# A change to a kernel

A Trainium2 kernel in Tile. Each change is traced through the code before it is run; then its result is given, and at the end why.

## The inputs

From the reference program:

~~~python
D_MODEL = 1024
BATCH = 1
SEQ = 256
DEPTH = 2
GRID_W = 64
MEM_LEN = 256
HEAD_DIM = 64
Q_BLOCK = 128
ROPE_THETA = 10000.0
LN_EPS = 1e-5
RMS_EPS = 1e-6
NA_HEADS = 4
NA_ROWS = 8
NA_COLS = 16
GQA_HEADS = 8
GQA_KV_HEADS = 2
GQA_GROUP = GQA_HEADS // GQA_KV_HEADS
MLA_HEADS = 4
MLA_Q_RANK = 256
MLA_KV_RANK = 128
MLA_NOPE = 64
MLA_ROPE = 32
MLA_V = 64
N_BRANCH = 3
A_WIDTH = NA_HEADS * HEAD_DIM
B_WIDTH = GQA_HEADS * HEAD_DIM
C_WIDTH = MLA_HEADS * MLA_V
IN_SPLITS = (A_WIDTH, A_WIDTH, A_WIDTH,
             B_WIDTH, GQA_KV_HEADS * HEAD_DIM, GQA_KV_HEADS * HEAD_DIM,
             MLA_Q_RANK, MLA_KV_RANK, MLA_ROPE,
             N_BRANCH * D_MODEL)
IN_COLS = sum(IN_SPLITS)
MEM_HEADS = 4
MEM_HEAD_DIM = D_MODEL // MEM_HEADS
D_FF = ((8 * D_MODEL // 3 + 127) // 128) * 128
N_EXPERTS = 8
TOP_K = 2
N_DENSE = (DEPTH + 1) // 2
N_MOE = DEPTH // 2
ALPHA = (2 * DEPTH) ** 0.25
BETA = (8 * DEPTH) ** -0.25
ATT_HEADS = D_MODEL // HEAD_DIM
MAX_REACH = 2048
def setup_inputs(seed=0):
    out = dict(first_inputs(seed))
    for name, value in second_inputs(seed + 1).items():
        if name != "x":
            out[name + "_2"] = value
    return out
def setup_inputs(seed=0):
    import zlib
    import numpy as np
    out = dict(_drawn_inputs(seed))
    spreads = {}
    factors = {'na_rpb': 2.83,
     'gqa_q_norm': 8.0,
     'gqa_k_norm': 8.0,
     'mla_q_norm': 4.377,
     'mla_kv_norm': 3.814,
     'ssm_a_re_2': 200.0,
     'ssm_glu_b_2': 8.0,
     'ssm_a_im_2': 30.76,
     'ssm_log_dt_2': 34.648,
     'ssm_b_re_2': 42.792,
     'ssm_b_im_2': 42.856,
     'ssm_c_re_2': 43.44,
     'ssm_c_im_2': 42.568}
    for name, (base, spread) in spreads.items():
        noise = np.random.default_rng([zlib.crc32(name.encode()), seed]).standard_normal(out[name].shape)
        drawn = base * np.exp(spread * noise) if base else spread * noise
        out[name] = jnp.asarray(drawn.astype(out[name].dtype))
    for name, factor in factors.items():
        out[name] = (out[name] * factor).astype(out[name].dtype)
    return out
~~~

## The kernel

This version passes the check below. Parts that the changes do not touch are left out, as marked.

~~~python
import math
from contextlib import ExitStack, contextmanager, nullcontext
import numpy as np
import concourse.bass as bass
import concourse.tile as tile
from concourse import mybir
from concourse.bass import ds, ts
F32 = mybir.dt.float32
F32R = mybir.dt.float32r
I32 = mybir.dt.int32
BF16 = mybir.dt.bfloat16
AF = mybir.ActivationFunctionType
ALU = mybir.AluOpType
AX = mybir.AxisListType
PSUM = bass.MemoryType.PSUM
P = 128
T = 256
D = 1024
DEPTH = 2
ALPHA = (2 * DEPTH) ** 0.25
LN_EPS = 1e-5
RMS_EPS = 1e-6
D_FF = 2816
NE = 8
NEG = -1e30
RAW, WHL, LNF = 6, 4, 2
QB = "naqk"
MSHARE, ESHARE, GSHARE = 0, 1, 2
OSHARE = 0
PGA = False
OPOOL = (1, 4)
SPARE = 0
BRO = (0, 1, 2)
SPW = 4
EO = True
V0, V1, V2, V3 = (0, 512), (512, 512), (512, 256), (768, 256)
START = (0, 1, 2, 3)
FILL = (((V0, V2), (V3,)), ((V0, V2), (V3,)), ((0, 1), (2, 3)))
GXW = 1
SP = (4, 4, 4, 6)
SSMAT = (1, 2, 3, 4, 5, 6, 7)
SSMC = (1, 4)
XR, RR = 4, 2
ER, EX, EL, EY = 3, 1, 5, 24
EARLY = ([(0, i) for i in range(4, 9)] + [(ER, i) for i in range(5)] + [(EL, 0), (EL, 1)],
         [(EX, 16), (EX, 17), (0, EY)])
def AFF(nc):
    return nc.gpsimd
def ROTE(nc):
    return nc.vector
def NRM(nc):
    return nc.vector
HT = 128
C_LNG, C_LNB = 0, 56
C_MQ, C_MKV = 112, 116
C_PRE = 118
C_PSC = 134
C_D, C_GB = 150, 154
C_N = 158
class Cat:
    def __init__(self, *xs):
        self.at = [(x, k) for x in xs for k in range(x[0].shape[1])]
    def __getitem__(self, i):
        return _CatPart(self, i)
class _CatPart:
    def __init__(self, cat, i):
        self.cat, self.i = cat, i
    def __getitem__(self, key):
        x, k = self.cat.at[key[1]]
        return x[self.i][(key[0], k) + tuple(key[2:])]
class Net:
    def __init__(self, ctx, tc, I):
        self.tc, self.nc, self.I = tc, tc.nc, I
        nc = self.nc
        E = ctx.enter_context
        self.const = E(tc.tile_pool(name="const", bufs=1))
        self.rawpool, self.rawat = E(tc.tile_pool(name="raw", bufs=RAW)), dict(tag="raw")
        self.wh = E(tc.tile_pool(name="wh", bufs=WHL))
        self.wl = E(tc.tile_pool(name="wl", bufs=WHL))
        self.keep = E(tc.tile_pool(name="keep", bufs=1))
        self.act = None
        self.sm = E(tc.tile_pool(name="sm", bufs=2))
        self.pm = E(tc.tile_pool(name="pm", bufs=3, space=PSUM))
        self.pt = E(tc.tile_pool(name="pt", bufs=2, space=PSUM))
        self.ready = {}
        self.due = []
        self.hold = None
        self.turn = self.share = self.spare = 0
        self.after = None
        self.step = None
        self.ring, self.ringat = None, -1
        self.cst = {}
        for n in ("ident", "pp"):
            t = self.const.tile(list(I[n].shape), F32, name=n)
# ... lines 95 to 99 left out
    def phase(self, name):
        with self.tc.tile_pool(name=name, bufs=1, reuse_waits="tile") as p:
            old, self.act = self.act, p
            yield p
            self.act = old
    def mmps(self, name="ps", tag="ps"):
        return self.pm.tile([P, 512], F32, tag=tag, name=name, bufs={"ps": 3, "sc": 2, "pv": 1}[tag])
    def tps(self, name="tp"):
        return self.pt.tile([P, 512], F32, tag="tp", name=name)
    def bcast(self, row, n, tag, bufs=1):
        t = self.keep.tile([P, n], F32, tag=tag, name=tag, bufs=bufs)
        self.rowload(t, row)
        return t
    def rsqrt(self, out, var, n, eps, scale=1.0):
        v = self.nc.vector
        ve = self.sm.tile([P, n], F32, tag="rs_v", name="rs_v", bufs=3)
        t = self.sm.tile([P, n], F32, tag="rs_t", name="rs_t", bufs=3)
        v.tensor_scalar(ve, var, scale, eps, op0=ALU.mult, op1=ALU.add)
        v.tensor_scalar(t.bitcast(I32), ve.bitcast(I32), 1, None, op0=ALU.arith_shift_right)
        v.tensor_scalar(out.bitcast(I32), t.bitcast(I32), -1, 0x5F375A86, op0=ALU.mult, op1=ALU.add)
        v.tensor_scalar(ve, ve, -0.5, None, op0=ALU.mult)
        for _ in range(3):
            if n == 1:
                v.tensor_scalar(t, out, out, ve, op0=ALU.mult, op1=ALU.mult)
                v.tensor_scalar(out, t, 1.5, out, op0=ALU.add, op1=ALU.mult)
            else:
                v.tensor_tensor(t, out, out, op=ALU.mult)
                v.tensor_tensor(t, t, ve, op=ALU.mult)
                v.scalar_tensor_tensor(out, t, 1.5, out, op0=ALU.add, op1=ALU.mult)
    def fetch(self, src, name="w"):
        k, n = src.shape
        raw = None
        if self.ring:
            self.ringat += 1
            raw = self.ring[self.ringat % len(self.ring)]()
        if raw is None:
            raw = self.rawpool.tile([P, k // P, n], F32, name=f"{name}_r", **self.rawat)
        else:
            raw = raw[:, :k // P, :n]
        self.fetched = self.nc.sync.dma_start(raw, src.rearrange("(k p) c -> p k c", p=P))
        return raw
    def wtile(self, src, name="w"):
        nc = self.nc
        k, n = src.shape
        kb = k // P
        raw = self.ready.pop((src.tensor.name, src.offset), None)
        if raw is None:
            raw = self.fetch(src, name)
        self.turn += 1
        sub = nc.vector
        after = None
        if self.spare or self.share and self.turn % self.share == 0:
            sub, after = nc.gpsimd, self.after if self.spare else None
            self.spare = max(0, self.spare - 1)
        if sub is nc.gpsimd and self.hold:
            self.hold[0] -= 1
            after = self.hold[1] if self.hold[0] < 0 else after
        queue = self.tc.issue_after(after.ins) if after else nullcontext()
        H = self.wh.tile([P, kb, n], F32R, tag="wh", name=f"{name}_h")
        L = self.wl.tile([P, kb, n], F32R, tag="wl", name=f"{name}_l")
        if isinstance(raw, list):
            parts = [(raw[a], a, a + 1) for a in range(kb)]
        else:
            step = max(1, 1024 // n)
            parts = [(raw[:, a:min(kb, a + step)], a, min(kb, a + step)) for a in range(0, kb, step)]
        for r, a, b in parts:
            nc.scalar.copy(H[:, a:b], r)
            with queue:
                sub.tensor_tensor(L[:, a:b], r, H[:, a:b].bitcast(F32), op=ALU.subtract)
        return H, L
    def split(self, src, H, L, scale=None):
        nc = self.nc
        if scale is None:
            ins = nc.scalar.copy(H, src)
            nc.vector.tensor_tensor(L, src, H.bitcast(F32), op=ALU.subtract)
        else:
            ins = nc.scalar.activation(H, src, AF.Copy, scale=scale)
            nc.vector.scalar_tensor_tensor(L, src, scale, H.bitcast(F32), op0=ALU.mult, op1=ALU.subtract)
        return ins
    def mm3(self, ps, sH, sL, mH, mL, first, last, skip=False):
        mm = self.nc.tensor.matmul
        mm(ps, sH, mH, start=first, stop=False, skip_group_check=skip)
        mm(ps, sL, mH, start=False, stop=False, skip_group_check=skip)
        mm(ps, sH, mL, start=False, stop=last, skip_group_check=skip)
    def xT(self, kb, tag, bufs=1):
        pool = self.act
        if tag == "x":
            pool, bufs = self.keep, 2
        H = pool.tile([P, kb, T], F32R, tag=tag + "h", name=tag + "h", bufs=bufs)
        L = pool.tile([P, kb, T], F32R, tag=tag + "l", name=tag + "l", bufs=bufs)
        return H, L
    def lin_tok(self, x, w, c0, n, evac, name="w", tag="ps", lag=False):
# ... lines 192 to 197 left out
        def go(h, a, H, L):
            for k in range(a, min(kb, a + 2)):
                self.mm3(ps[h][:, :n], xH[:, k, ts(h, P)], xL[:, k, ts(h, P)], H[:, k - a], L[:, k - a],
                         k == 0, k == kb - 1)
        for a in steps:
            H, L = self.wtile(w[a * P:min(kb, a + 2) * P, c0:c0 + n], name)
# ... lines 204 to 214 left out
    def lin_tok_pair(self, x, w, evac):
        for c in range(2):
            self.lin_tok(x, w, 512 * c, 512, evac(c), name="wpo", tag=("ps", "sc")[c], lag=(c == 1))
    def lin_feat(self, x, w, c0, n, evac, name="w", tag="ps"):
        for c in range(0, n, 2 * P):
            ps = self.mmps(tag=tag)
            self.feat_mm(x, w, c0 + c, [ps[:, ts(i, T)] for i in range(2)], name, bank=True)
            for i in range(2):
                evac(c // P + i, ps[:, ts(i, T)])
    def feat_mm(self, x, w, c0, outs, name="w", bank=False):
        n = len(outs) - 1
        kb = w.shape[0] // P
        for a in range(0, kb, 4):
            b = min(kb, a + 4)
            H, L = self.wtile(w[a * P:b * P, c0:c0 + P * len(outs)], name)
            for i, o in enumerate(outs):
                for k in range(a, b):
                    self.mm3(o, H[:, k - a, ts(i, P)], L[:, k - a, ts(i, P)], x[0][:, k], x[1][:, k],
                             k == 0 and not (bank and i), k == kb - 1 and not (bank and i < n), bank)
    def transpose_to(self, src, x, k0, half, nblk, gcol=None, bcol=None, scale=None):
        nc = self.nc
        xH, xL = x
        for a in range(0, nblk, 4):
            b = min(nblk, a + 4)
            tp = self.tps()
            for k in range(a, b):
                nc.tensor.transpose(tp[:, ts(k - a, P)], src[:, ts(k, P)], self.ident)
            dst = slice(k0 + a, k0 + b)
            hh, ll = xH[:, dst, ts(half, P)], xL[:, dst, ts(half, P)]
            src3 = tp[:, :(b - a) * P].rearrange("p (k t) -> p k t", t=P)
            if gcol is None:
                self.split(src3, hh, ll, scale)
            elif bcol is None:
                for k in range(a, b):
                    self.evacuated = self.split(src3[:, k - a], hh[:, k - a], ll[:, k - a], gcol[:, k:k + 1])
            else:
                for k in range(a, b):
                    g, o = gcol[:, k:k + 1], bcol[:, k:k + 1]
                    f = src3[:, k - a]
                    if a == 0:
                        nc.scalar.activation(f, f, AF.Identity, scale=g, bias=o)
                    else:
                        nc.vector.tensor_scalar(f, f, g, o, op0=ALU.mult, op1=ALU.add)
                self.evacuated = self.split(src3, hh, ll)
    def ln_sums(self, r, st):
        for c in range(2):
            self.nc.vector.bn_stats(st[:, c], r[:, ts(c, 512)])
    def ln_stats(self, r, st=None):
        v = self.nc.vector
        mv = self.sm.tile([P, 2], F32, tag="ln_mv", name="ln_mv")
        rs = self.sm.tile([P, 1], F32, tag="ln_rs", name="ln_rs")
        nb = self.sm.tile([P, 1], F32, tag="ln_nb", name="ln_nb")
        if st is None:
            st = self.sm.tile([P, 2, 6], F32, tag="ln_st", name="ln_st")
            self.ln_sums(r, st)
        v.bn_aggr(mv, st.rearrange("p a b -> p (a b)"))
        self.rsqrt(rs, mv[:, 1:2], 1, LN_EPS)
        v.tensor_scalar(nb, mv[:, 0:1], rs, -1.0, op0=ALU.mult, op1=ALU.mult)
        return mv[:, 0:1], rs, nb
    def ln_scale(self, r, rs, nb):
        for c in range(2):
            self.nc.scalar.activation(r[:, ts(c, 512)], r[:, ts(c, 512)], AF.Identity, scale=rs, bias=nb)
    def layer_norm(self, r, idx, half, x):
        _, rs, nb = self.ln_stats(r)
        self.ln_scale(r, rs, nb)
        self.transpose_to(r, x, 0, half, 8, self.pp[:, C_LNG + 8 * idx:], self.pp[:, C_LNB + 8 * idx:])
    def affine(self, rs, idx, hs):
        self.due.append((rs, idx, hs))
    def settle(self):
        for d in self.due:
            self.affine_now(*d)
        del self.due[:]
    def affine_now(self, rs, idx, hs):
        for c in range(2):
            sl = ts(c, 512)
            with self.tc.issue_after(self.fetched.ins):
                g = self.bcast(self.I["lng"][idx, sl], 512, "lngt")
                b = self.bcast(self.I["lnb"][idx, sl], 512, "lnbt")
            for r, h in zip(rs, hs):
                AFF(self.nc).tensor_tensor(h[:, sl], r[:, sl], g, op=ALU.mult)
                AFF(self.nc).tensor_tensor(h[:, sl], h[:, sl], b, op=ALU.add)
    def rowload(self, t, row):
        src = bass.AP(tensor=row.tensor, offset=row.offset, ap=[[0, P], [1, t.shape[-1]]])
        self.nc.sync.dma_start(t, src)
    def rtile(self):
        return self.keep.tile([P, D], F32, tag="rt", name="rt", bufs=2)
    def new_h(self):
        return [self.keep.tile([P, D], F32, tag=f"h{t}", name=f"h{t}", bufs=1) for t in range(2)]
    def embed(self):
        nc = self.nc
        self.h = self.new_h()
        x = self.xT(8, "x")
        rs = [self.rtile(), self.rtile()]
        for t in range(2):
            nc.sync.dma_start(rs[t], self.I["x"][ts(t, P), :])
            self.layer_norm(rs[t], 0, t, x)
        self.affine(rs, 0, self.h)
        return x
    def residual_sum(self, x, w, mid=None):
        r = [self.rtile(), self.rtile()]
        def evac(c):
            def f(t, ps):
                self.nc.vector.scalar_tensor_tensor(r[t][:, ts(c, 512)], self.h[t][:, ts(c, 512)], ALPHA, ps,
                                                    op0=ALU.mult, op1=ALU.add)
            return f
        for c in range(2):
            self.lin_tok(x, w, c * 512, 512, evac(c), name="wres", lag=(c == 1))
            if mid and c == 0:
                mid(r)
        return r
    def residual(self, x, w, idx):
        r = self.residual_sum(x, w)
        xo = self.xT(8, "x")
        for t in range(2):
            self.layer_norm(r[t], idx, t, xo)
        self.affine(r, idx, self.h)
        return xo
    def att_scores(self, heads):
        ps = [self.mmps("sc", "sc") for _ in heads]
        for t in range(2):
            for o, (q, k) in zip(ps, heads):
                self.nc.tensor.matmul(o[:, ts(t, T)], q[:, ts(t, P)], k, start=True, stop=True)
        return ps
    def att_probs(self, ps, scale, bias=None, pr=None):
        nc, v = self.nc, self.nc.vector
        if pr is None:
            pr = self.act.tile([P, 2, T], F32, tag="pr", name="pr", bufs=4)
        mx = self.sm.tile([P, 2], F32, tag="mx", name="mx", bufs=4)
        ng = self.sm.tile([P, 2], F32, tag="ng", name="ng", bufs=4)
        sm = self.sm.tile([P, 2], F32, tag="sm", name="sm", bufs=4)
        src = ps.rearrange("p (i k) -> p i k", k=T)
# ... lines 346 to 360 left out
    def att_pT(self, pr, parts=None):
        nc = self.nc
        tp = self.tps()
# ... lines 364 to 366 left out
        tp = tp.rearrange("p (k q) -> p k q", q=T)
        if parts:
            pT = [self.act.tile([P, 2, T], F32R, tag=n, name=n, bufs=4) for n in parts]
            self.split(tp, *pT)
        else:
            pT = self.act.tile([P, 2, T], F32, tag="pT", name="pT", bufs=4)
            nc.scalar.copy(pT, tp)
        return pT
    def att_pv(self, vs, pTs):
        ps = self.mmps("pv", "pv")
        for kb in range(2):
            for i in range(2):
                self.nc.tensor.matmul(ps[64 * i:64 * i + 64, :T], vs[i][kb], pTs[i][:, kb], start=kb == 0,
                                      stop=kb == 1, skip_group_check=True)
        return ps[:, :T]
    def rope(self, dst, src, cos, sin, half, tmp):
        v = self.nc.vector
        n = src.shape[1]
# ... lines 385 to 394 left out
    def load_tok(self, name, tag=None, pool=None):
        a = self.I[name]
        t = (pool or self.const).tile([P, 2, a.shape[1]], F32, name=name, tag=tag or name)
        self.nc.sync.dma_start(t, a.rearrange("(t p) c -> p t c", p=P))
        return t
    def hybrid(self, x, l):
        nc, v, act = self.nc, self.nc.vector, self.act
        I = self.I
# ... lines 403 to 408 left out
        gn = self.sm.tile([P, 2, 64], F32, tag="gqan", name="gqan", bufs=1)
# ... lines 410 to 412 left out
        z = [act.tile([P, 1440], F32, tag=f"z{t}", name=f"z{t}") for t in range(2)]
        def ev(c0, n):
            def f(t, ps):
                if n > 256:
                    nc.scalar.copy(z[t][:, c0:c0 + n // 2], ps[:, :n // 2])
                    nc.vector.tensor_copy(z[t][:, c0 + n // 2:c0 + n], ps[:, n // 2:])
                else:
                    nc.scalar.copy(z[t][:, c0:c0 + n], ps)
            return f
# ... lines 422 to 424 left out
        for t in range(2):
            cz = z[t][:, 1024:1408]
            ss = self.sm.tile([P, 2], F32, tag="css", name="css")
            rr = self.sm.tile([P, 2], F32, tag="crr", name="crr")
            sq = act.tile([P, 256], F32, tag="scrA", name="csq")
# ... lines 430 to 436 left out
        qkT = act.tile([P, 4, T], F32, tag="naqk", name="naqk")
        self.lin_feat(x, w, 0, 512, lambda b, ps: nc.scalar.mul(qkT[:, b], ps, 0.125 if b < 2 else 1.0), name="wna")
        qc = [act.tile([P, 4, 96], F32, tag=f"qc{t}", name=f"qc{t}") for t in range(2)]
        kc = [act.tile([P, 4, 96], F32, tag=f"kc{t}", name=f"kc{t}") for t in range(2)]
        vc = [act.tile([P, 4, 64], F32, tag=f"vc{t}", name=f"vc{t}") for t in range(2)]
        def ev_q(t, ps):
            nc.scalar.copy(qc[t], ps.rearrange("p (h d) -> p h d", d=96))
        def ev_kv(t, ps):
            p4 = ps.rearrange("p (h c d) -> p h c d", c=2, d=64)
            nc.scalar.copy(kc[t][:, :, :64], p4[:, :, 0])
            nc.vector.tensor_copy(vc[t], p4[:, :, 1])
        self.lin_tok((cx[0][:, :2], cx[1][:, :2]), I["mla_w_uq"][l], 0, 384, ev_q, name="wuq")
        self.lin_tok((cx[0][:, 2:], cx[1][:, 2:]), I["mla_w_ukv"][l], 0, 512, ev_kv, name="wukv")
        qcT = act.tile([96, 4, T], F32, tag="qcT", name="qcT")
        kcT = act.tile([96, 4, T], F32, tag="kcT", name="kcT")
        for t in range(2):
            tmp = act.tile([P, 2, 5, 16], F32, tag="scrC", name="ctmp")
# ... lines 454 to 465 left out
        def attend(pairs, y0, scale, bias=None):
            def finish(b, hs, pTs):
                o = self.att_pv([vv for _, _, vv in hs], pTs)
                self.split(o, yT[0][:, y0 + b], yT[1][:, y0 + b])
            for b, hs in enumerate(pairs):
# ... lines 471 to 474 left out
                for i, (q, k, _) in enumerate(hs):
                    pr = None
                    s = sc[i] if split else self.att_scores([(q, k)])[0]
                    if bias is not None:
                        pr = act.tile([P, 2, T], F32, tag="pr", name="nab", bufs=4)
# ... lines 480 to 482 left out
        def hv(f, h):
            return [f[t][:, h * 64:h * 64 + 64] for t in range(2)]
# ... lines 485 to 489 left out
        qb = act.tile([P, 4, T], F32, tag=QB, name="qb")
        kb = act.tile([P, T], F32, tag="kb", name="kb")
        for t in range(2):
            qk = z[t][:, 256:896].rearrange("p (h d) -> p h d", d=64)
            sq = act.tile([P, 10, 64], F32, tag="scrA", name="gsq")
            ss = self.sm.tile([P, 10], F32, tag="gss", name="gss")
            rr = self.sm.tile([P, 10], F32, tag="grr", name="grr")
# ... lines 497 to 503 left out
            tmp = act.tile([P, 2, 10, 32], F32, tag="scrC", name="gtmp")
# ... lines 505 to 512 left out
        def gq(h):
            r = slice(64 * (h // 4), 64 * (h // 4) + 64)
            return (qb[r, h % 4], kb[r], hv(zv, h // 4))
# ... lines 516 to 520 left out
        def gates(br, c):
            for t in range(2):
                gt[br, c, t] = act.tile([P, 512], F32, tag=f"gt{t}", name=f"gt{t}", bufs=3)
            self.lin_tok(x, w, 1952 + 1024 * br + 512 * c, 512,
                         lambda t, ps: nc.scalar.activation(gt[br, c, t], ps, AF.Tanh, scale=0.5), name="wg")
        def project(br, nm, k0, kn, c):
            def ev_p(t, ps):
                g, m = gt[br, c, t], mg[t][:, ts(c, 512)]
                if br == BRO[0]:
                    v.scalar_tensor_tensor(m, g, 1.0, ps, op0=ALU.add, op1=ALU.mult)
                else:
                    v.scalar_tensor_tensor(ps, g, 1.0, ps, op0=ALU.add, op1=ALU.mult)
                    v.tensor_tensor(m, m, ps, op=ALU.add)
            self.lin_tok((yT[0][:, k0:k0 + kn], yT[1][:, k0:k0 + kn]), I[nm][l], 512 * c, 512, ev_p, name="wp")
        branches = (("w_proj_a", 0, 2), ("w_proj_b", 2, 4), ("w_proj_c", 6, 2))
        todo = [(br, c) for br in BRO for c in range(2)]
        def more(n):
            for _ in range(n):
                if todo:
                    gates(*todo.pop(0))
# ... lines 541 to 553 left out
    def mem_x(self, tag):
        x = self.xT(8, tag)
        self.mem = self.act
        m = self.act.tile([P, 2, D], F32, tag="mraw", name="mraw")
        self.nc.sync.dma_start(m, self.I["mem"].rearrange("(t p) c -> p t c", p=P))
        for t in range(2):
            self.transpose_to(m[:, t], x, 0, t, 8)
        return x
    def memory_k(self, l, memx, part):
        if part == 0:
            self.km = [self.kvp.tile([P, 8, T], F32R, tag="km" + q, name="km" + q) for q in "hl"]
        k = self.km
        self.lin_feat(memx, self.I["mem_wkv"][l], 256 * part, 256,
                      lambda b, ps: self.split(ps, *(a[:, 2 * part + b] for a in k)), name="wmk")
    def memory_v(self, l, memx, c0, n):
        if c0 == 0:
            self.vm = [self.act.tile([P, 2, D], F32R, tag="vm" + q, name="vm" + q) for q in "hl"]
        vm = self.vm
        self.lin_tok(memx, self.I["mem_wkv"][l], D + c0, n,
                     lambda t, ps: self.split(ps, *(a[:, t, c0:c0 + n] for a in vm)), name="wmv")
    def fill(self, memx, l, items, spare=0):
        self.spare = spare
        for i in items:
            if isinstance(i, tuple):
                self.memory_v(l, memx, *i)
            else:
                self.memory_k(l, memx, i)
        self.spare = 0
    def memory_attention(self, x, l, memx):
        nc, act = self.nc, self.act
        I = self.I
        self.fill(memx, l, FILL[l][0], SP[0])
        q = [self.mem.tile([P, 8, T], F32R, tag="mraw", name="qmh"), act.tile([P, 8, T], F32R, tag="qml", name="qml")]
# ... lines 587 to 591 left out
            ps = self.mmps("sc", "sc")
# ... lines 593 to 607 left out
    def ffn(self, x, l):
# ... lines 609 to 611 left out
        for c in range(11):
# ... lines 613 to 615 left out
            for j, ps in enumerate(pss):
                s = self.sm.tile([P, T], F32, tag="sil", name="sil", bufs=2)
# ... lines 618 to 623 left out
    def moe_setup(self, idx):
        nc, v, act = self.nc, self.nc.vector, self.act
        for n in ("iota128", "upper", "ones", "tri"):
            a = self.I[n]
            self.cst[n] = act.tile(list(a.shape), F32, name=n, tag="ssio" if n == "upper" else n)
            nc.sync.dma_start(self.cst[n], a)
        for n in ("upper", "ones"):
            self.cst[n + "16"] = act.tile([P, P], BF16, name=n + "16")
            v.tensor_copy(self.cst[n + "16"], self.cst[n])
        rr = act.tile([P, 8, NE], F32, tag="rtr", name="rtr")
        nc.sync.dma_start(rr, self.I["moe_router"][0].rearrange("(k p) e -> p k e", p=P))
        self.rgb = act.tile([P, 8, 2, NE], F32, tag="rgb", name="rgb")
# ... lines 636 to 642 left out
        self.rsum = act.tile([P, 2, NE], F32, tag="rsum", name="rsum")
        v.tensor_copy(self.rsum, ps[:, :2 * NE].rearrange("p (i e) -> p i e", e=NE))
    def prefetch(self, part):
        nc, act = self.nc, self.act
        if part == 0:
            hid = [act.tile([P, 22, P], F32, tag=t, name="early") for t in ("ehh", "ehl")]
# ... lines 649 to 651 left out
            t = self.rotp.tile([P, 4, 1024], F32, tag="rot", name="early")
            room += [t[:, i] for i in range(4)] + [self.rotp.tile([P, 1024], F32, tag="ssck", name="early")]
            room += [[self.keep.tile([P, 512], F32, tag=n, name="early") for n in ("lngt", "lnbt")]]
            room += [[self.sm.tile([P, 512], F32, tag="lnf", name="early", bufs=LNF) for _ in range(2)]]
        else:
            room = [act.tile([P, 1024], F32, tag=f"xg{q}", name="early", bufs=3) for q in "hl"]
            room += [[act.tile([P, 512], F32, tag=f"y{q}", name="early") for q in "hl"]]
        at = [(c + d, a) for c in range(0, 2560, 512) for d in (0, D_FF) for a in range(0, 8, 2)]
# ... lines 660 to 670 left out
    def logits(self, r, c):
        nc = self.nc
        if c == 0:
            self.lgps = [self.mmps("lg", "sc") for t in range(2)]
            self.rf = [self.act.tile([P, 8, P], F32, tag="xgh", name="rf", bufs=3) for t in range(2)]
# ... lines 676 to 688 left out
    def route(self, r):
# ... lines 690 to 692 left out
        def small(name, s=sh):
            return act.tile(s, F32, tag=name, name=name)
# ... lines 695 to 697 left out
        for t in range(2):
            rs, nb = self.stats[t]
            c = self.sm.tile([P, NE], F32, tag="rlc", name="rlc")
            v.scalar_tensor_tensor(c, self.rsum[:, 0], nb, self.rsum[:, 1], op0=ALU.mult, op1=ALU.add)
            v.scalar_tensor_tensor(lg[:, t], self.lgps[t][:, :NE], rs, c, op0=ALU.mult, op1=ALU.add)
        cmp, rank = (act.tile([P, 512], F32, tag="es", name=n, bufs=2) for n in ("rcmp", "rrank"))
        cmp = cmp[:, :4 * NE * NE].rearrange("p (t e i f) -> p t e i f", t=2, e=NE, i=2)
        s4 = [P, 2, NE, NE]
        other, own = lg.unsqueeze(2).to_broadcast(s4), lg.unsqueeze(3).to_broadcast(s4)
# ... lines 707 to 712 left out
        m16 = act.tile(sh, BF16, tag="rmask16", name="rmask16")
# ... lines 714 to 717 left out
        up, on = self.cst["upper16"], self.cst["ones16"]
# ... lines 719 to 726 left out
        self.cmax = act.tile([P, 1], I32, tag="rcmi", name="rcmi")
        v.tensor_copy(self.cmax, cm)
        self.lg = lg
    def gates(self):
# ... lines 731 to 733 left out
        mx = act.tile([P, 2], F32, tag="rmx", name="rmx")
        self.gate = act.tile(sh, F32, tag="rgate", name="rgate")
# ... lines 736 to 742 left out
    def pick(self, pos, e0):
        pt = self.act.tile([P, 2, 2, P], F32R, tag="ptm", name="ptm", bufs=2)
        for i in range(2):
            for t in range(2):
                ins = self.nc.vector.tensor_scalar(
                    pt[:, t, i], self.cst["iota128"], pos[:, t, e0 + i:e0 + i + 1], self.mask[:, t, e0 + i:e0 + i + 1],
                    op0=ALU.is_equal, op1=ALU.mult)
        return pt, ins
    def experts(self, acc, base, pairs):
# ... lines 752 to 754 left out
        if base:
            pos = act.tile([P, 2, NE], F32, tag="rpos2", name="rpos2")
            v.tensor_scalar(pos, self.pos, -float(base), None, op0=ALU.add)
        for e0 in pairs:
# ... lines 759 to 762 left out
            xg = [[act.tile([P, 8, P], F32R, tag=f"xg{q}", name=f"xg{q}", bufs=3) for q in "hl"] for i in range(2)]
# ... lines 764 to 777 left out
    def expert(self, e, xg, pt, acc, first):
# ... lines 779 to 781 left out
        tp = self.tps("pT")
# ... lines 783 to 787 left out
        ps_ = act.tile([P, 2, P], F32R, tag="pslot", name="pslot", bufs=2)
        nc.scalar.copy(ps_, tp[:, :256].rearrange("p (t s) -> p t s", s=P))
        gs = self.sm.tile([P, 1], F32, tag="gslot", name="gslot", bufs=2)
        v.tensor_copy(gs, tp[:, 256:257])
        hid = [act.tile([P, 22, P], F32R, tag=f"eh{q}", name=f"eh{q}") for q in "hl"]
        for c in range(6):
            n = min(512, D_FF - 512 * c)
            pa, pg = self.mmps("ea"), self.mmps("eg", "sc")
            for ps, c0 in ((pa, 512 * c), (pg, D_FF + 512 * c)):
                for a in range(0, 8, 2):
                    H, L = self.wtile(wgu[a * P:(a + 2) * P, c0:c0 + n], "we")
# ... lines 799 to 801 left out
            s = act.tile([P, 512], F32, tag="es", name="es", bufs=2)
# ... lines 803 to 814 left out
        py = [self.mmps("ey"), self.mmps("ey", "sc")]
        for c in range(2):
            for a in range(0, 22, 2):
                H, L = self.wtile(wd[a * P:(a + 2) * P, ts(c, 512)], "wd")
                for k in range(a, a + 2):
                    self.mm3(py[c], hid[0][:, k], hid[1][:, k], H[:, k - a], L[:, k - a], k == 0, k == 21)
            yh = act.tile([P, 512], F32R, tag="yh", name="yh")
            yl = act.tile([P, 512], F32R, tag="yl", name="yl")
# ... lines 823 to 832 left out
    def moe(self, x, w, idx, between, after):
        nc, v, act = self.nc, self.nc.vector, self.act
        self.moe_setup(idx)
        self.gcol, self.bcol = self.pp[:, C_LNG + 8 * idx:], self.pp[:, C_LNB + 8 * idx:]
# ... lines 837 to 840 left out
        hs = [self.keep.tile([P, 2, D], F32R, tag="x" + q, name="hs" + q, bufs=2) for q in "hl"]
# ... lines 842 to 848 left out
        self.slots = self.pick(self.pos, 0)
        self.gates()
        for c in range(2):
            gb = []
            for n in ("lng", "lnb"):
                gb.append(act.tile([P, 512], F32, tag="es", name=n, bufs=2))
                self.rowload(gb[-1], self.I[n][idx, ts(c, 512)])
            for t in range(2):
                h = self.h[t][:, ts(c, 512)]
                nc.gpsimd.tensor_tensor(h, r[t][:, ts(c, 512)], gb[0], op=ALU.mult)
                last = nc.gpsimd.tensor_tensor(h, h, gb[1], op=ALU.add)
        more = [t[:, 4 * i:4 * i + 4].rearrange("p (k a) t -> p k (a t)", a=2)
                for t in (self.keep.tile([P, 8, T], F32, tag="x" + q, name="more", bufs=2) for q in "hl")
                for i in range(2)]
        own = [lambda: None] * RAW
        self.ring = own + [lambda t=t: t for t in more[:XR]]
        self.ring += [lambda: self.rtile().rearrange("p (k c) -> p k c", c=512)] * RR
        self.share = MSHARE
        self.spare, self.after = SPARE, last
        steps = between()
        self.step = lambda ins: self.behind(ins, steps)
        self.experts(acc, 0, range(0, NE, 2))
        for _ in steps:
            pass
        self.share, self.step, self.after, self.ring = 0, None, None, None
        self.accst = [act.tile([P, 2, 6], F32, name=f"accst{t}") for t in range(2)]
        for t in range(2):
            self.ln_sums(acc[t], self.accst[t])
        ahead = {}
        for src in after:
            ahead[src.tensor.name, src.offset] = self.fetch(src, "we")
        n = nc.values_load(self.cmax[0:1, 0:1], min_val=0, max_val=T)
        with self.tc.If(n > P):
            main = self.rawpool, self.rawat
            self.rawpool, self.rawat = self.keep, dict(tag="rt", bufs=2)
            self.experts(acc, P, range(0, NE, 2))
            for t in range(2):
                self.ln_sums(acc[t], self.accst[t])
            self.rawpool, self.rawat = main
        self.ready.update(ahead)
    def behind(self, ins, steps):
        with self.tc.issue_after(ins.ins):
            next(steps, None)
    def moe_norm(self, idx, l):
        nc, v, act = self.nc, self.nc.vector, self.act
        g, b = (act.tile([P, D], F32, tag=f"xg{q}", name=f"xg{q}", bufs=3) for q in "hl")
        self.rowload(g, self.I["lng"][idx])
        self.rowload(b, self.I["lnb"][idx])
        gp = act.tile([P, 2, 8], F32, tag="gpre", name="gpre")
        for i, c in enumerate((C_LNG, C_LNB)):
            v.tensor_tensor(gp[:, i], self.pp[:, c + 8 * idx:c + 8 * idx + 8],
                            self.pp[:, C_PRE + 8 * l:C_PRE + 8 * l + 8], op=ALU.mult)
        x = self.xT(8, "x")
        for t in range(2):
            _, rs, nb = self.ln_stats(self.h[t], self.accst[t])
            self.ln_scale(self.h[t], rs, nb)
            self.transpose_to(self.h[t], x, 0, t, 8, gp[:, 0], gp[:, 1])
        for t in range(2):
            nc.gpsimd.tensor_tensor(self.h[t], self.h[t], g, op=ALU.mult)
            last = nc.gpsimd.tensor_tensor(self.h[t], self.h[t], b, op=ALU.add)
        self.hold = [2, last]
        return x
    def rms_scale(self, tmp, after):
        nc, v, act = self.nc, self.nc.vector, self.act
        one = act.tile([P, P], F32, tag=tmp[0], name="rone", bufs=tmp[1])
        nc.gpsimd.memset(one, 1.0)
        ss = self.sm.tile([P, 2], F32, tag="pn_s", name="pn_s")
        rs = act.tile([P, 2], F32, name="pn_r")
        for t in range(2):
            with self.tc.issue_after(after.ins):
                nc.scalar.activation(self.rtile(), self.h[t], AF.Square, accum_out=ss[:, t:t + 1])
        ps = self.tps("row")
        for t in range(2):
            self.rsqrt(rs[:, t:t + 1], ss[:, t:t + 1], 1, RMS_EPS, 1.0 / D)
            dg = act.tile([P, P], F32, tag=tmp[0], name="rdg", bufs=tmp[1])
            v.tensor_scalar(dg, self.ident, rs[:, t:t + 1], None, op0=ALU.mult)
            nc.tensor.matmul(ps[:, ts(t, P)], one, dg, start=True, stop=True)
        row = act.tile([P, T], F32, name="rrow")
        nc.scalar.copy(row, ps[:, :T])
        return rs, row
    def post_norm(self, x, w, l, out=None):
        nc, v = self.nc, self.nc.vector
        gg = [self.bcast(self.I["post_norm_2"][l, ts(c, 512)], 512, n) for c, n in enumerate(("lngt", "lnbt"))]
        y = [self.rtile(), self.rtile()]
        ss = [self.sm.tile([P, 2], F32, tag="po_s", name="po_s") for t in range(2)]
        def ev(c):
            def f(t, ps):
                j = self.sm.tile([P, 512], F32, tag="lnf", name="sqj", bufs=LNF)
# ... lines 937 to 941 left out
                rs = self.sm.tile([P, 1], F32, tag="po_r", name="po_r")
                self.rsqrt(rs, ss[t][:, 0:1], 1, RMS_EPS, 1.0 / D)
                for d in range(2):
                    sl = ts(d, 512)
# ... lines 946 to 951 left out
    def pre_norm(self, l):
        x = self.xT(8, "x")
        for t in range(2):
            self.transpose_to(self.h[t], x, 0, t, 8, self.pp[:, C_PRE + 8 * l:])
        return x
    def horner(self, p, x, cs):
        v = self.nc.vector
        v.tensor_scalar(p, x, cs[0], None, op0=ALU.mult)
        for c in cs[1:]:
            v.scalar_tensor_tensor(p, p, c, x, op0=ALU.add, op1=ALU.mult)
    def exp_parts(self, x, n, name):
        v = self.nc.vector
        S = [P, n]
        xx, k, f, q = (self.act.tile(S, F32, tag=f"{name}{i}", name=f"{name}{i}") for i in range(4))
        ki = self.act.tile(S, I32, tag=f"{name}i", name=f"{name}i")
# ... lines 967 to 979 left out
    def ssm_prepare(self):
        nc, v, act = self.nc, self.nc.vector, self.act
        I = self.I
        S = [P, 16]
        rot = self.rotp
        def small(name):
            return (rot if name == "ss_r" else act).tile(S, F32, tag=name, name=name)
        def tt(o, a, b, op):
            v.tensor_tensor(o, a, b, op=op)
            return o
        par = act.tile([P, 3, 16], F32, tag="ssp", name="ssp")
# ... lines 991 to 1027 left out
        F = math.factorial
# ... lines 1029 to 1052 left out
        self.cmat = rot.tile([P, 2, 16, 32], F32, tag="ssck", name="ssck")
        for p0 in range(0, 16, 8):
            yield
            q8 = slice(p0, p0 + 8)
            B = [P, 8, 32]
            krb, kib = (a[:, q8].unsqueeze(2).to_broadcast(B) for a in (kr, ki))
            cm = [act.tile(B, F32, tag=f"ssc{i}", name=f"ssc{i}") for i in range(2)]
            t5 = act.tile(B, F32, tag="ssct", name="ssct")
# ... lines 1061 to 1069 left out
        W = HT + 1
        iot = act.tile([P, W], F32, tag="ssio", name="ssio")
        nc.sync.dma_start(iot, I["iota256"][:, :W])
        self.rot = rot.tile([P, 2, 16, W], F32, tag="rot", name="rot")
        for q4 in range(0, 16, 2):
            yield
            B = [P, 2, W]
            it = iot.unsqueeze(1).to_broadcast(B)
            phb, plb = (a[:, q4:q4 + 2].unsqueeze(2).to_broadcast(B) for a in (ph, pl))
            f = act.tile(B, F32, tag="ssc0", name="ssf")
            g = act.tile(B, F32, tag="ssc1", name="ssg")
# ... lines 1081 to 1094 left out
        self.nsin = rot.tile([P, 16], F32, name="nsin")
        v.tensor_scalar(self.nsin, self.rot[:, 1, :, HT], -1.0, None, op0=ALU.mult)
    def ssm(self, u):
        nc, v, act = self.nc, self.nc.vector, self.act
        mm = nc.tensor.matmul
        NH = T // HT
        B = [P, 2 * NH, HT]
        zs = []
        for po in range(4):
            del zs[:]
            for pq in range(4):
# ... lines 1106 to 1113 left out
                m1 = act.tile([P, 2, T], F32, tag="sm1", name="sm1", bufs=5)
                q = [act.tile([P, 2, T], F32, tag="sm2", name="sm2", bufs=4) for _ in range(2)]
# ... lines 1116 to 1124 left out
                for h in range(NH):
                    if h:
                        ini = self.sm.tile([P, 2], F32, tag="sini", name="sini")
# ... lines 1128 to 1151 left out
            t2 = self.sm.tile([P, T], F32, tag="sil", name="sg", bufs=2)
# ... lines 1153 to 1158 left out
    def silu2(self, dst, ps, row, held=True):
        s = self.sm.tile([P, T], F32, tag="sil", name="sil", bufs=2)
        u = ps if held else dst
        self.nc.vector.tensor_tensor(u, ps, row, op=ALU.mult)
        self.nc.scalar.activation(s, u, AF.Tanh, scale=0.5)
        self.nc.vector.scalar_tensor_tensor(dst, s, 1.0, u, op0=ALU.add, op1=ALU.mult)
    def causal_scores(self, heads):
        ps = [self.tps("sc") for _ in heads]
        for cols, keys, qs in ((slice(0, P), slice(0, P), slice(0, P)), (slice(P, 3 * P), slice(0, T), slice(P, T))):
            for o, (q, k) in zip(ps, heads):
                self.nc.tensor.matmul(o[:, cols], q[:, qs], k[:, keys], start=True, stop=True)
        return ps
    def causal_probs(self, pr, ps, scale, bias):
        nc, v = self.nc, self.nc.vector
        mx, ng, sm = (self.sm.tile([P, 2], F32, tag=n, name=n, bufs=4) for n in ("mx", "ng", "sm"))
# ... lines 1174 to 1185 left out
    def causal_pT(self, pr):
        pT = self.epool.tile([P, 3 * P], F32, tag="pT", name="pT", bufs=4)
        tp = self.tps()
        for i in range(3):
            self.nc.tensor.transpose(tp[:, ts(i, P)], pr[:, ts(i, P)], self.ident)
        self.nc.scalar.copy(pT, tp[:, :3 * P])
        return pT
    def causal_pv(self, vs, pTs):
        ps = self.mmps("pv", "pv")
        mm = self.nc.tensor.matmul
        o = [ps[64 * i:64 * i + 64, :T] for i in range(2)]
        for i in range(2):
            mm(o[i], vs[i][0], pTs[i][:, :T], start=True, stop=False, skip_group_check=True)
        for i in range(2):
            mm(o[i][:, P:], vs[i][1], pTs[i][:, T:], start=False, stop=True, skip_group_check=True)
        return ps[:, :T]
    def even(self, x):
        nc, v, act = self.nc, self.nc.vector, self.act
        I = self.I
        w = I["even_w_in_2"][0]
        self.epool = act
        rs, row = self.rms_scale(("pT", 4), self.evacuated)
        re = self.load_tok("rope_e", pool=act)
        bias = act.tile([P, 3 * P], F32, name="dil_bias")
        nc.sync.dma_start(bias, I["dil_bias"])
        y = act.tile([P, 4, T], F32, tag="su", name="su")
        qkT = [act.tile([P, 8, T], F32, tag=n, name=n) for n in ("eqT", "ekT")]
        vv = act.tile([P, 2, D], F32, tag="ev", name="ev")
        gs = act.tile([P, 4, T], F32, tag="egs", name="egs")
        mx = self.xT(8, "x")
        ga = {}
        def scaled(dst):
            return lambda t, ps: nc.scalar.activation(dst(t), ps, AF.Copy, scale=rs[:, t:t + 1])
        def qk(i, c):
# ... lines 1220 to 1222 left out
            B = [P, 2, 8, 8]
            co, si = (re[:, :, 8 * j:8 * j + 8].unsqueeze(2).to_broadcast(B) for j in range(2))
            t1, t2 = (act.tile(B, F32, tag="etmp", name="etmp", bufs=2) for _ in range(2))
# ... lines 1226 to 1234 left out
        def values(c):
            self.lin_tok(x, w, 2 * D + 512 * c, 512, scaled(lambda t: vv[:, t, ts(c, 512)]), name="wev")
        def gate(b, ps):
            ga[b] = act.tile([P, T], F32, tag="ega", name="ega", bufs=2)
            self.silu2(ga[b], ps, row)
        def attend(b):
            if b % 2:
                prs = [self.sm.tile([P, 512], F32, tag="lnf", name="epr", bufs=LNF) for i in range(2)]
            else:
                prs = [self.keep.tile([P, 512], F32, tag=n, name="epr") for n in ("lngt", "lnbt")]
# ... lines 1245 to 1250 left out
            m = self.sm.tile([P, T], F32, tag="sil", name="sil", bufs=2)
            (nc.gpsimd if PGA else v).tensor_tensor(m, o, ga[b], op=ALU.mult)
            self.split(m, mx[0][:, b], mx[1][:, b], 0.5)
        self.share, self.spare = ESHARE, 4
        with self.phase("ssm"):
            self.bmat = self.act.tile([P, 4, 2, P], F32, tag="ssb", name="ssb")
            nc.sync.dma_start(self.bmat, I["ssm_b"])
            pairs = self.ssm(y)
            def step(n):
                for _ in range(n):
                    next(pairs, None)
            def state():
                self.lin_feat(x, w, 4096, 512, lambda b, ps: v.tensor_tensor(y[:, b], ps, row, op=ALU.mult), name="weu")
            def gate_s(i):
                self.lin_feat(x, w, 4608 + 256 * i, 256, lambda b, ps: self.silu2(gs[:, 2 * i + b], ps, row),
                              name="wegs")
# ... lines 1267 to 1283 left out
        self.share = GSHARE
        with self.phase("glu"):
# ... lines 1286 to 1289 left out
            hb = self.sm.tile([P, 4], F32, tag="ghb", name="ghb", bufs=1)
            v.tensor_scalar(hb, self.pp[:, C_GB:C_GB + 4], 0.5, None, op0=ALU.mult)
            def glu(b, ps):
                s = self.sm.tile([P, T], F32, tag="sil", name="sil", bufs=2)
                nc.scalar.activation(s, ps, AF.Tanh, scale=0.5, bias=hb[:, b:b + 1])
                v.scalar_tensor_tensor(s, s, 1.0, y[:, b], op0=ALU.add, op1=ALU.mult)
                v.tensor_tensor(s, s, gs[:, b], op=ALU.mult)
                self.split(s, smx[0][:, b], smx[1][:, b], 0.125)
# ... lines 1298 to 1300 left out
    def odd(self, x, out):
        nc, v, act = self.nc, self.nc.vector, self.act
        I = self.I
        w = I["odd_w_in_2"][0]
        inv = act.tile([P, 4, 16], F32, name="invc")
        nc.sync.dma_start(inv, I["inv_count"])
        self.spare, self.share = SP[3], OSHARE
        rs, row = self.rms_scale(("pn", 5), self.evacuated)
        mixed = self.xT(16, "hid")
        Z = 16
        g2 = nc.gpsimd
        def pool(b, ps):
            g = b // 4
            win = 2 << g
            u = act.tile([P, Z + T], F32, tag="pu", name="pu", bufs=2)
# ... lines 1316 to 1318 left out
            while sh < win:
                nx = act.tile([P, Z + T], F32, tag="pn", name="pn", bufs=5)
# ... lines 1321 to 1323 left out
            m = self.sm.tile([P, T], F32, tag="sil", name="pmx", bufs=2)
# ... lines 1325 to 1329 left out
        gs = act.tile([P, 16, T], F32, tag="ogs", name="ogs")
        self.lin_feat(x, w, 2048, 2048, lambda b, ps: self.silu2(gs[:, b], ps, row, False), name="wog")
        yx = self.xT(16, "oy")
        for g in range(4):
            def ev(b, ps, g=g):
                b = 4 * g + b
                s = self.sm.tile([P, T], F32, tag="sil", name="sil", bufs=2)
                v.scalar_tensor_tensor(s, ps, self.pp[:, C_PSC + b:C_PSC + b + 1], gs[:, b],
                                       op0=ALU.mult, op1=ALU.mult)
                self.split(s, yx[0][:, b], yx[1][:, b], 0.5)
# ... lines 1340 to 1342 left out
    def run(self, out):
        I = self.I
# ... lines 1345 to 1376 left out
def tile_kernel(tc, I, out):
    with ExitStack() as ctx:
        Net(ctx, tc, I).run(out)
def layout(inputs):
    f = np.float32
    a = {n: np.ascontiguousarray(v) for n, v in inputs.items()}
    I = {n: a[n] for n in (
# ... lines 1384 to 1391 left out
    def cols(v):
        return v.reshape(-1, P).T
# ... lines 1394 to 1405 left out
    def pairs(v):
        return v.reshape(16, 2, 64).transpose(1, 2, 0).reshape(P, 16)
# ... lines 1408 to 1420 left out
    def rope_tab(seq_ang):
        return np.concatenate([np.cos(seq_ang), np.sin(seq_ang)], axis=1).astype(f)
    def axial(rot):
        n = rot // 4
        fr = f(10000.0) ** (-np.arange(n, dtype=f) / f(n))
        return np.concatenate([r[:, None].astype(f) * fr, c[:, None].astype(f) * fr], axis=1)
# ... lines 1427 to 1430 left out
    mult = (dl <= 128).astype(int) + (dl % 4 == 0) + (dl % 16 == 0)
    mult = np.where(dl >= 0, mult, 0)
# ... lines 1433 to 1446 left out
def kernel(**inputs):
# ... lines 1448 to 1451 left out
    arrays, I = {}, {}
    for n, v in layout(inputs).items():
        arrays[f"in_{n}_dram"] = v
        I[n] = nc.dram_tensor(f"in_{n}_dram", v.shape, mybir.dt.from_np(v.dtype), kind="ExternalInput").ap()
    out = nc.dram_tensor("out_0_dram", (1, T, D), F32, kind="ExternalOutput").ap()
# ... lines 1457 to 1461 left out
~~~

## The check

Each version is built for the chip and then run in the instruction-level simulator with its race detector on. The run must end, and the outputs must be finite and agree with the reference within bounds. A version can fail by a data race, a semaphore race, a deadlock, NaN or inf, wrong values, a read of memory that it has not written, or a refusal by the build. The simulator fills memory that was never written with NaN and refuses most reads of bytes that still belong to an earlier tile. Tile gives a tile its slot at its first write; tiles of one tag take their slots in the order in which the code first writes them, while other ready work may be reordered; a deadlock over slots is found when the kernel is built. The race detector takes semaphore waits and drains, with what follows from them, as order. Queue order serves between TensorE's matmuls and transposes, except in the row-tile case below; on another engine it does not order a compute instruction's write after an earlier compute instruction's read, whatever the distance. It also counts as data races, when nothing orders them, two engines on one PSUM bank and 32-partition quadrant, reads included; two matmuls from different row tiles of one tiling mode into one bank and quadrant; and two Pool instructions in which different Q7 cores both read or both write the same 16 partitions, the cores being counted from each operand's start partition. A wait on an engine's compute instruction covers its earlier compute instructions. Most reads of SBUF or PSUM bytes last written under another tensor's name are refused, padding included.

## Change 1, to the kernel above

~~~diff
--- before.py
+++ after.py
@@ -84,6 +84,8 @@
         self.pt = E(tc.tile_pool(name="pt", bufs=2, space=PSUM))
         self.ready = {}
         self.due = []
+        self.done = {}
+        self.own = 0
         self.hold = None
         self.turn = self.share = self.spare = 0
         self.after = None
@@ -142,13 +144,17 @@
         nc = self.nc
         k, n = src.shape
         kb = k // P
+        if (src.tensor.name, src.offset) in self.done:
+            return self.done.pop((src.tensor.name, src.offset))
         raw = self.ready.pop((src.tensor.name, src.offset), None)
         if raw is None:
             raw = self.fetch(src, name)
         self.turn += 1
         sub = nc.vector
         after = None
-        if self.spare or self.share and self.turn % self.share == 0:
+        if self.own:
+            self.own -= 1
+        elif self.spare or self.share and self.turn % self.share == 0:
             sub, after = nc.gpsimd, self.after if self.spare else None
             self.spare = max(0, self.spare - 1)
         if sub is nc.gpsimd and self.hold:
@@ -231,12 +237,12 @@
                 for k in range(a, b):
                     self.mm3(o, H[:, k - a, ts(i, P)], L[:, k - a, ts(i, P)], x[0][:, k], x[1][:, k],
                              k == 0 and not (bank and i), k == kb - 1 and not (bank and i < n), bank)
-    def transpose_to(self, src, x, k0, half, nblk, gcol=None, bcol=None, scale=None):
+    def transpose_to(self, src, x, k0, half, nblk, gcol=None, bcol=None, scale=None, tag=None):
         nc = self.nc
         xH, xL = x
         for a in range(0, nblk, 4):
             b = min(nblk, a + 4)
-            tp = self.tps()
+            tp = self.mmps("tp", tag) if tag else self.tps()
             for k in range(a, b):
                 nc.tensor.transpose(tp[:, ts(k - a, P)], src[:, ts(k, P)], self.ident)
             dst = slice(k0 + a, k0 + b)
@@ -269,7 +275,7 @@
             self.ln_sums(r, st)
         v.bn_aggr(mv, st.rearrange("p a b -> p (a b)"))
         self.rsqrt(rs, mv[:, 1:2], 1, LN_EPS)
-        v.tensor_scalar(nb, mv[:, 0:1], rs, -1.0, op0=ALU.mult, op1=ALU.mult)
+        self.centred = v.tensor_scalar(nb, mv[:, 0:1], rs, -1.0, op0=ALU.mult, op1=ALU.mult)
         return mv[:, 0:1], rs, nb
     def ln_scale(self, r, rs, nb):
         for c in range(2):
@@ -877,6 +883,14 @@
         ahead = {}
         for src in after:
             ahead[src.tensor.name, src.offset] = self.fetch(src, "we")
+        self.ready.update(ahead)
+        self.spare, self.after = 2, None
+        for src in after[:2]:
+            k = src.tensor.name, src.offset
+            self.done[k] = self.wtile(src, "weu")
+            del ahead[k]
+        ready, self.ready = self.ready, {}
+        done, self.done = self.done, {}
         n = nc.values_load(self.cmax[0:1, 0:1], min_val=0, max_val=T)
         with self.tc.If(n > P):
             main = self.rawpool, self.rawat
@@ -885,7 +899,7 @@
             for t in range(2):
                 self.ln_sums(acc[t], self.accst[t])
             self.rawpool, self.rawat = main
-        self.ready.update(ahead)
+        self.ready, self.done = ready, done
     def behind(self, ins, steps):
         with self.tc.issue_after(ins.ins):
             next(steps, None)
@@ -900,13 +914,15 @@
                             self.pp[:, C_PRE + 8 * l:C_PRE + 8 * l + 8], op=ALU.mult)
         x = self.xT(8, "x")
         for t in range(2):
-            _, rs, nb = self.ln_stats(self.h[t], self.accst[t])
+            with self.tc.issue_after(self.centred.ins) if t else nullcontext():
+                _, rs, nb = self.ln_stats(self.h[t], self.accst[t])
             self.ln_scale(self.h[t], rs, nb)
-            self.transpose_to(self.h[t], x, 0, t, 8, gp[:, 0], gp[:, 1])
+            self.transpose_to(self.h[t], x, 0, t, 8, gp[:, 0], gp[:, 1], tag="sc" if t else None)
         for t in range(2):
             nc.gpsimd.tensor_tensor(self.h[t], self.h[t], g, op=ALU.mult)
             last = nc.gpsimd.tensor_tensor(self.h[t], self.h[t], b, op=ALU.add)
-        self.hold = [2, last]
+        self.hold = [0, last]
+        self.own = 2
         return x
     def rms_scale(self, tmp, after):
         nc, v, act = self.nc, self.nc.vector, self.act
~~~

### Trace

1. The diff, hunk by hunk.
 - `__init__`: adds the dict `done` and the counter `own`.
 - `wtile`: returns an (H, L) pair from `done` if the key is there; `own` forces `nc.vector` for the subtract. Tags `wh`, `wl` (4 slots each).
 - `transpose_to`: new `tag`, so the PSUM tile may come from `pm` instead of `pt`.
 - `ln_stats`: stores the last instruction as `self.centred`.
 - `moe`: before the `If`, two of the fetched weights are split into H/L and kept in `done`; `ready` and `done` are emptied for the `If` and restored after it.
 - `moe_norm`: the second half's `ln_stats` is queued behind `centred`, its transposes use tag `sc`, `hold` becomes `[0, last]` and `own` becomes 2.

2. `moe` before the `If`. `ahead` gets one raw tile per source; `self.ring` was set to `None` just above, so `fetch` takes `raw = self.rawpool.tile(...)`. Then `self.ready.update(ahead)`. For the first source, `wtile` finds nothing in `done` and pops the raw from `ready`. `own` is 0, `spare` is 2, so `sub` is `nc.gpsimd`, `after` is `self.after`, which is `None`, and `spare` becomes 1. For the second, `spare` becomes 0. `self.hold` is still `None` unless `moe_norm` has run earlier; the printed code sets it only there. So `queue` is `nullcontext()`, usable repeatedly. `del ahead[k]` removes a key that the loop above put there. The type of `after` is fixed in `run`, which is left out; `after[:2]` needs a sequence, and nothing printed contradicts one.

3. Operands of the new subtracts. `L[:, a:b]`, `r` and `H[:, a:b].bitcast(F32)` are all SBUF, on GpSimd. The Trainium skill's PSUM page bars GpSimd only from PSUM, so this is legal. H is written by `nc.scalar.copy` before the read, raw by the DMA; Tile orders both across engines. All operands start at partition 0, so each Q7 core keeps its own 16 partitions. Closed.

4. Can the `If` body starve for `wh` or `wl` slots? Two H and two L tiles live across the `If`, as their matmuls come later. Four slots minus two leaves two per tag. In `expert` each `wtile` in the `wd` loop is followed at once by its matmuls: `for k in range(a, a + 2): self.mm3(...)`. So tile 1 takes a free slot, tile 2 the other, and tile 3 waits for tile 1's six `mm3` matmuls. Those wait on tile 1 and `hid`. In the middle, tile 10 waits on tile 8 likewise; the last waits on the one two before. The gate/up loop has the same shape with its matmul lines left out. Slots come from a free pool, not from a fixed rotation, so a held tile does not block the ring; two circulating slots suffice. The two early tiles have their first writes before the `If`, so their slots are taken in code order.

5. The raw pool in the `If`. It is swapped to `self.keep` with tag `rt`, 2 slots, as before. Two of the `raw` slots now get their last readers before the `If`, which frees them sooner. No new demand.

6. Could the `If` body pick up a wrong cached tile? `ready, self.ready = self.ready, {}` and the same for `done` leave both empty, so every expert weight is fetched anew. Afterwards `self.ready, self.done = ready, done` restores the dicts: the rest of `ahead` in `ready`, two pairs in `done`. The two keys were popped from `ready`, so no stale raw stays. H and L are written outside the conditional, so they exist whether or not the branch runs.

7. Consumption of `done`. The key is `(src.tensor.name, src.offset)`, the same key that `ready` used, so a later `wtile` of that source receives the tile of that source. Would the shape match? The raw tile under this key already had to have the consumer's shape; H and L copy `k // P` and `n` from the same source. The name "weu" matches `lin_feat(x, w, 4096, 512, ...)`, whose first group makes two calls, a = 0 and a = 4, each [P, 4, 256]. The order inside `even` is left out, but two free slots let other weights pass first in any unlagged loop. `pop` prevents reuse.

8. `own` and `hold`. After `moe_norm`, the next two `wtile` calls that miss `done` take `nc.vector` and leave `spare` alone. A third on GpSimd with `hold` still set would make `hold[0]` −1 and be queued after `last`. `[0, last]` is a nonempty list and therefore true. Is there a cycle? `last` waits for the `h` transposes, its own multiply and the row loads; none of them needs a later weight. Both Vector subtracts wait on raw and H, and on a free `wl` slot for L. No cycle.

9. `sc` transposes. `mmps("tp", "sc")` gives [P, 512] F32, one bank, from the 2 `sc` slots; no slot is added, and banks stay 3 + 2 + 1 + 2 = 8. For t = 1: a = 0 takes one, a = 4 the other. Earlier `sc` holders, `eg` and `ey`, are read out within `expert`; the router's `lgps` are read in `route`. Each is freed without needing `moe_norm`. Could stale `has_written` bits spoil a transpose? Tag `tp` had the same exposure, so that alone closes nothing; each block is written by the same `nc.tensor.transpose` call, a single complete operation with no accumulation group open in the bank. ScalarE and VectorE then work in place on fp32 columns of different tiles or the same bank; Tile serialises pairs of engines in one bank. The affine at a = 0 is ScalarE, at a = 4 VectorE, then `split` reads the whole `src3`.

10. `issue_after(self.centred.ins)`. At t = 0 `nullcontext()` is used and `ln_stats` sets `centred`. At t = 1 the edge goes from Vector instructions of the second half to the first half's `nb`. The first half needs `accst[0]`, `mv`, `rs`, all produced without the second half; tags `ln_mv`, `ln_rs`, `ln_nb` have 2 slots, so neither half waits for the other's release. `v.tensor_scalar` returns an object with `.ins`. The edge is NoSync, and data dependencies keep their own semaphores. No deadlock.

11. Weighing. No arithmetic changes: subtracts move between engines, one half's transposes move bank. The riskiest access is the H/L pair held across the `If`, written before it and read after it; it is closed by the two remaining slots per tag and the matmuls placed directly after each `wtile`. What stays open lies in left-out lines: the list type of `after` and the order in `even`. The forecast is that the version passes.

Verdict before the run: it passes the check (chance of passing: 86 in 100).

### Result

The version deadlocked.

~~~text
DeadlockException: Deadlock detected!
Tile weq_r_25155 (needed by I-25156, InstDMACopy from kernel.py::141) is waiting for a slot of tag 'raw' of pool 'raw' (bufs=6); all of that tag's slots are held by we_r_16758, we_r_16760, we_r_16762, we_r_16764, weq_r_25072, weq_r_25090.
Tile we_h_16895 (needed by I-16788, BassTileConditionalBlock from kernel.py::895) is waiting for a slot of tag 'wh' of pool 'wh' (bufs=4); only 2 of that tag's slots are held (by weu_h_16766, weu_h_16770), but this control-flow block can't start until as many are free as its body uses.
If the tiles on a line above must be live at the same time, raise bufs= for their tag or give some of them another tag.
  line 1473, in kernel: with tile.TileContext(nc, schedule_with_timeline_sim=True) as tc:
~~~

## Trying a fix

The `wh` line of the message says that the conditional block needs as many free slots as its body uses, while `weu_h_16766` and `weu_h_16770` hold two of 4. The body's `wtile` calls in `experts` fill all four. The two tiles come from `self.done[k] = self.wtile(src, "weu")`; their matmuls need the `x` that `moe_norm` makes from `acc` after the block. Neither side can move. The `raw` line is a follower: four `we_r` tiles and two `weq_r` tiles wait behind it. Tag `wl` has the same shape. The repair tried here keeps the early pairs out of `wh` and `wl`. Tags `xh` and `xl` of `keep` outlive the phase, and their `more` slots, 8 KiB each, go idle after the first `experts`, so no memory is added.

~~~diff
--- before.py
+++ after.py
@@ -141,5 +141,5 @@
         self.fetched = self.nc.sync.dma_start(raw, src.rearrange("(k p) c -> p k c", p=P))
         return raw
-    def wtile(self, src, name="w"):
+    def wtile(self, src, name="w", into=None):
         nc = self.nc
         k, n = src.shape
@@ -162,6 +162,9 @@
             after = self.hold[1] if self.hold[0] < 0 else after
         queue = self.tc.issue_after(after.ins) if after else nullcontext()
-        H = self.wh.tile([P, kb, n], F32R, tag="wh", name=f"{name}_h")
-        L = self.wl.tile([P, kb, n], F32R, tag="wl", name=f"{name}_l")
+        if into:
+            H, L = into
+        else:
+            H = self.wh.tile([P, kb, n], F32R, tag="wh", name=f"{name}_h")
+            L = self.wl.tile([P, kb, n], F32R, tag="wl", name=f"{name}_l")
         if isinstance(raw, list):
             parts = [(raw[a], a, a + 1) for a in range(kb)]
@@ -886,7 +889,9 @@
         self.ready.update(ahead)
         self.spare, self.after = 2, None
-        for src in after[:2]:
+        room = [self.keep.tile([P, 2, 1024], F32R, tag="x" + q, name="weu" + q, bufs=2) for q in "hl"]
+        for i, src in enumerate(after[:2]):
             k = src.tensor.name, src.offset
-            self.done[k] = self.wtile(src, "weu")
+            into = [t[:, i].rearrange("p (k c) -> p k c", c=src.shape[1]) for t in room]
+            self.done[k] = self.wtile(src, "weu", into)
             del ahead[k]
         ready, self.ready = self.ready, {}
~~~

The block finds all four `wh` and `wl` slots free again. In `xh` and `xl`, `hs` keeps one slot through the block and the early pairs take the one that `more` leaves; the next `x` then takes the slot of `hs`. The risk is `mx` in `even`, which needs the early pairs' slot: their matmuls must come before its first write. The left-out order likely has `state` first, since `ssm` reads `y`. A pass is likely. Chance of passing: 80 in 100.

The patched version passed the check.

The pass confirms that the block starts once the early pairs stay out of `wh` and `wl`. "fill all four" is not shown: the message proves only that the body uses more than two. The message names `wh` alone; whether `wl` also needed the move was not tested. That `state` comes first was a guess about left-out lines. The patch cures the fault; the early splits must now wait for `more` to be released. The patched version was not run on a chip.

## Why change 1 failed

The deciding rule comes from the message: a control-flow block "can't start until as many are free as its body uses". Before the change, the prefetched weights were held across the block only as raw tiles, and the body stayed off that tag through `self.rawpool, self.rawat = self.keep, dict(tag="rt", bufs=2)`. Their H and L tiles were made only after the block.

On a chip. The build stops while the instructions are being ordered, so no program exists and nothing reaches a chip.

The trace in hindsight. Step 4 went wrong. It reached the right place and counted right, "Four slots minus two leaves two per tag", then closed with "two circulating slots suffice". That treated the body as unrolled code whose tiles take slots one after another. A Tile `If` is scheduled as a discrete unit; that its slots must be free before it starts was not considered. The body's swap of the raw pool was a hint: `wh` and `wl` have no such swap.

Step 5 holds: later fetches sit in `raw` slots, as `weq_r_25072` and `weq_r_25090` show, but the patch leaves that tag as it was and the deadlock is gone. Steps 8 and 10 found no cycle through `hold` or `centred`, and the patched version passed with both in place. Step 11 repeated step 4's error as the closing line for the riskiest access.

To carry over. When a change keeps a tile that the body does not use live across a Tile `If`, subtract its slot from that tag's `bufs` and compare the remainder with what the body uses of the tag as a whole unit, not with what rotation inside the body could manage. Then check whether the tile's release depends on something the body writes, or on anything else that can run only after the block.
